# A change to a kernel

A Trainium2 kernel in raw Bass. Each change is traced through the code before it is run; then its result is given, and at the end why.

## The inputs

From the reference program:

~~~python
D_MODEL = 1024
BATCH = 1
SEQ = 256
DEPTH = 1
GRID_W = 64
D_MIX = D_MODEL
HEAD_DIM = 64
N_Q_HEADS = 8
N_KV_HEADS = 2
GQA_GROUP = N_Q_HEADS // N_KV_HEADS
ATTN_W = N_Q_HEADS * HEAD_DIM
KV_W = N_KV_HEADS * HEAD_DIM
LRU_W = D_MIX - ATTN_W
LRU_BLOCKS = 8
LRU_BW = LRU_W // LRU_BLOCKS
LRU_C = 8.0
CONV_W = 4
CONV_PAD_L = 2
ROPE_THETA = 10000.0
ROPE_HALF = HEAD_DIM // 2
Q_BLOCK = 128
N_EXPERTS = 32
TOP_K = 4
D_FF = D_MODEL
SWIGLU_ALPHA = 1.702
SWIGLU_LIMIT = 7.0
MOE_BLOCK = 256
NORM_EPS = 1e-5
IN_W = ATTN_W + 2 * KV_W + 2 * LRU_W
DEPTH_2 = 2
MEM_LEN = 256
N_EVEN = (DEPTH_2 + 1) // 2
N_ODD = DEPTH_2 // 2
EPS = 1e-6
A_HEADS = 4
A_WIDTH = D_MODEL // 2
HEAD_DIM_2 = A_WIDTH // A_HEADS
IDX_HEADS = 16
IDX_DIM = 64
TOPK_MAX = 256
ROPE_THETA_2 = 500000.0
POOL_WINDOWS = (2, 4, 8, 16)
B_WIDTH = D_MODEL - A_WIDTH
POOL_GROUP = B_WIDTH // len(POOL_WINDOWS)
AB_SIZES = (A_WIDTH, A_WIDTH, A_WIDTH, B_WIDTH, IDX_HEADS * IDX_DIM, IDX_HEADS, IDX_DIM)
C_HEADS = 4
def setup_inputs(seed=0):
    out = dict(first_inputs(seed))
    for name, value in second_inputs(seed + 1).items():
        if name != "x":
            out[name + "_2"] = value
    return out
def setup_inputs(seed=0):
    import zlib
    import numpy as np
    out = dict(_drawn_inputs(seed))
    spreads = {}
    factors = {'b_gate': 7.039,
     'b_up': 8.0,
     'b_down': 6.932,
     'norm_cross_2': 8.0,
     'norm_mem_2': 5.876,
     'a_q_norm_2': 8.0,
     'a_k_norm_2': 8.0,
     'conv_b_in_2': 5.544,
     'conv_dw_b_2': 3.117,
     'conv_ln_b_2': 6.406,
     'cross_q_norm_2': 8.0,
     'cross_k_norm_2': 8.0}
    for name, (base, spread) in spreads.items():
        noise = np.random.default_rng([zlib.crc32(name.encode()), seed]).standard_normal(out[name].shape)
        drawn = base * np.exp(spread * noise) if base else spread * noise
        out[name] = __import__('jax').numpy.asarray(drawn.astype(out[name].dtype))
    for name, factor in factors.items():
        out[name] = (out[name] * factor).astype(out[name].dtype)
    return out
~~~

## The kernel

This version passes the check below. Parts that the changes do not touch are left out, as marked.

~~~python
from contextlib import ExitStack
import numpy as np
import concourse.bass as bass
from concourse import mybir
F32 = mybir.dt.float32
I32 = mybir.dt.int32
ALU = mybir.AluOpType
ACT = mybir.ActivationFunctionType
AX = mybir.AxisListType.X
P = 128
T = 256
D = 1024
# ... lines 13 to 53 left out
    return loads_of(AT["moe"] + j)
VECS = [("norm1", 8), ("norm2", 8), ("final", 8), ("mix0", 8), ("mix1", 8), ("cross0", 8), ("cross1", 8),
        ("mem0", 8), ("mem1", 8), ("ffn0", 8), ("ffn1", 8), ("gq", 1), ("gk", 1), ("conv_w", 16),
        ("conv_b", 4), ("lru_b", 16), ("lam", 8), ("attn_g", 4), ("lru_g", 4), ("aq", 1), ("ak", 1),
        ("pool_scale", 4), ("cin_b", 16), ("dw", 8 * TAPS), ("dw_b", 8), ("ln_g", 8), ("ln_b", 8),
        ("cqg0", 2), ("cqg1", 2), ("ckg0", 2), ("ckg1", 2), ("eps5", 1), ("eps6", 1)]
VAT = {}
NV = 0
for _name, _n in VECS:
# ... lines 63 to 69 stand in the diff
for _name, _n in TABLES:
    TAT[_name] = NT
    NT += _n
RES = {1: 0, 3: 1, 4: 2, 5: 3, 6: 4, 7: 5}
STATS = (0, 2, 3, 5, 7, 9, 11, 13)
DEVS = (0, 2, 4, 8, 10, 12, 14, 16)
SCALED = {0: 0, 2: 1, 3: 2, 4: 3, 5: 4, 6: 5, 7: 6}
UNSCALED = {2: 0, 3: 2, 4: 3, 5: 4, 6: 5, 7: 6}
def stat_bank(n):
# ... lines 79 to 91 left out
    def link(self, ins):
        self.mark(ins)
        self.settle()
def build(nc, x, mem, stream, vecs, tables, moe_b, b_down, w_router, b_router, mem_kv, out):
    with ExitStack() as ctx:
        def sb(name, shape, dt=F32):
            return ctx.enter_context(nc.sbuf_tensor(name, shape, dt))
# ... lines 99 to 111 left out
        tsq = sb("tsq", [P, 2, 512])
        tv = sb("tv", [P, 2, 512])
# ... lines 114 to 132 left out
        PS = [ctx.enter_context(nc.psum_tensor(f"bank{i}", [P, 512], F32)) for i in range(8)]
        def V(name, i=0, n=1):
            return vec[:, VAT[name] + i:VAT[name] + i + n]
        def tb(name):
            return tab[:, TAT[name]:TAT[name] + dict(TABLES)[name]]
        def reg(a, *shape, rows=P):
            n = int(np.prod(shape))
            v = B[0:rows, a:a + n]
            if len(shape) == 2:
                return v.rearrange("p (a b) -> p a b", a=shape[0])
            if len(shape) == 3:
                return v.rearrange("p (a b c) -> p a b c", a=shape[0], b=shape[1])
            return v
        def two(bank):
            return PS[bank][:, :].rearrange("p (a t) -> p a t", a=2)
        def over(ap, n):
            return ap.unsqueeze(1).broadcast_to((P, n, ap.shape[-1]))
        def along(ap, n):
            return ap.unsqueeze(2).broadcast_to((ap.shape[0], ap.shape[1], n))
# ... lines 152 to 188 left out
        iqr = reg(0, 8, T)
        ikn = reg(2048, T)
        iw = reg(2560, 2, 16)
        dqk = reg(2592, 8, T)
        dv = reg(4640, 2, 512)
        up = reg(5664, 4, 272)
        w1 = reg(6752, 4, 272)
        w2 = reg(7840, 4, 272)
        mix = reg(9680, 8, T)
# ... lines 198 to 203 stand in the diff
        cqn = [reg(8192, 8, T), reg(0, 8, T)]
        co = [reg(10240, 8, T), reg(2048, 8, T)]
        rmem = reg(12304, T)
        def held(i, a):
            return ring[:, HELD + i, :].rearrange("p (a b) -> p a b", a=a)
        memT = held(0, 8)
        kst = [held(1, 8), ckn[1]]
        vst = [held(2, 2), cvt[1]]
        memn = held(3, 8)
# ... lines 213 to 227 left out
        kept = {8: (flat(xn)[:, 0:D], flat(xn)[:, D:2 * D]), 9: (flat(sq)[:, 0:D], flat(sq)[:, D:2 * D]),
                7: (flat(xg)[:, 0:D], flat(xg)[:, D:2 * D]), 10: (flat4(prob), flat4(pT)),
                11: (flat(tsq), flat(tv))}
        GATE_BANKS = (4, 5, 6, 7, 0, 1, 4, 5)
        hstd = [std[:, :], prob[:, 0, :, :].rearrange("p b t -> p (b t)"), prob[:, 1, 0, :]]
        landed = [sem(f"landed{s}") for s in range(RING)]
        names = """x_loaded consts_loaded router_loaded mem_loaded bd_loaded pads_ready units_done
            sq_ready stat_mm std_ready xn_ready res_ready dve_chain act_chain
            xg_ready ssum_ready rb_ready un_ready down_mm
            lam_exp lx_ready xc_ready qraw_ready qsq_ready vk_ready lgate_ready hstat_mm hstd_ready rot_mm
            qn_ready lru_mm lru_ev lgsq_ready m_ready mult_ready lru_ready
            score_mm nmax_ready exp_done probs_ready pT_mm pT_ready o_mm o_ready
# ... lines 240 to 247 stand in the diff
            f_sig f_h conv_sig hp_ready diag_ready dwc_mm cross_ready hc_pe hc_dve lnsum_mm lnd_ready lnsq_ready
            lnstd_ready lnz_ready lnsig_ready yc_ready out_stored""".split()
        S = {n: sem(n) for n in names}
        moe_sem_names = """sel_ready selg_ready selT_mm selT_ready xa_mm xgt_ready xs_mm xs_ready y_mm y_ready
            y_zero wscat_mm chain chain2
            g_mm g_ready u_mm u_ready tg_mm tu_mm sig_in sig_ready h_ready""".split()
        M = {n: sem(f"moe_{n}") for n in moe_sem_names}
        def nth(n, w):
            return 2 * n + (w + 1)
        block = ctx.enter_context(nc.Block())
        @block.sync
        def _(sp):
            for dst, src in ((vec, vecs), (xT, x)):
                sp.dma_start(dst[:], src).then_inc(S["x_loaded"], 16)
            sp.dma_start(tab[:, TAT["ident"]:TAT["ones"] + P], tables[:, TAT["ident"]:TAT["ones"] + P])\
                .then_inc(S["x_loaded"], 16)
            for u in range(HELD):
                if u == 2:
                    for lo, hi in ((0, TAT["ident"]), (TAT["ones"] + P, NT)):
# ... lines 267 to 270 left out
            for dst, src in ((wr, w_router), (br, b_router), (mbias, moe_b)):
                sp.dma_start(dst[:], src).then_inc(S["router_loaded"], 16)
# ... lines 273 to 321 left out
        def _(pool):
            pool.memset(lxp[:, :, 0:2], 0.0).then_inc(S["pads_ready"], 1)
            pool.memset(lxp[:, :, 258:260], 0.0).then_inc(S["pads_ready"], 1)
            pool.memset(kz[:, :, :], 0.0).then_inc(S["pads_ready"], 1)
# ... lines 326 to 331 left out
            pool.wait_ge(S["res_ready"], 4)
            pool.dma_start(bd[:, :], b_down).then_inc(S["bd_loaded"], 16)
            pool.memset(G[:, :, E:E + 1], 0.0).then_inc(S["pads_ready"], 1)
            pool.memset(key[:, :, E:E + 1], -1.0)
            pool.memset(key2[:, :, E:E + 1], -1.0).then_inc(S["pads_ready"], 1)
            pool.memset(lg[:, :, E:E + 4], 3.0e38).then_inc(S["pads_ready"], 1)
            pool.memset(yS[:, 0:256], 0.0).then_inc(M["y_zero"], 1)
            pool.memset(yS[:, 256:512], 0.0).then_inc(M["y_ready"], 1)
# ... lines 340 to 345 stand in the diff
            pool.wait_ge(S["res_ready"], 4 * 4)
            pool.memset(hp[:, :, 0:30], 0.0).then_inc(S["pads_ready"], 1)
            pool.wait_ge(S["mem_back"], 16)
            pool.wait_ge(S["xn_ready"], 4 * (SCALED[5] + 1))
            pool.wait_ge(S["units_done"], AT["conv_in"] + 1)
            pool.dma_start(xg[:, :, :], mem_kv[2].rearrange("p (a t) -> p a t", a=8)).then_inc(S["mem_back"], 16)
        @block.tensor
        def _(pe):
# ... lines 354 to 357 left out
            def stationary(u, dst, rhs, ready=None, after=None):
                await_unit(u)
                for m in range(2):
                    for k in range(C):
                        if ready is not None and m == 0:
                            pe.wait_ge(ready[0], ready[1] + k // ready[2] + 1)
                        mm = pe.matmul(dst[:, m, :], tile(u, m * C + k), rhs[:, k, :], start=(k == 0),
# ... lines 365 to 372 left out
            def stat(n):
                pe.wait_ge(S["ssum_ready"], n + 1)
                for b in range(2):
                    for c in range(2):
                        mm = pe.matmul(PS[stat_bank(n)][:, b:b + 1], sq[:, c, b * P:(b + 1) * P], tb("ones")[:, 0:1],
                                       start=(c == 0), stop=(c == 1))
                if n == 2:
                    for b in range(2):
                        mm = pe.matmul(PS[stat_bank(n)][:, 2 + b:3 + b], un[:, 0, b * P:(b + 1) * P],
                                       tb("ones")[:, 0:1], start=True, stop=True)
                mm.then_inc(S["stat_mm"], 1)
            def spread(n):
                pe.wait_ge(S["std_ready"], DEVS[n] + (4 if n == 2 else 2))
                for bank, src in ((4, nst), (7, nst2)) if n == 2 else ((stat_bank(n), nst),):
                    for b in range(2):
                        mm = pe.matmul(PS[bank][:, b * P:(b + 1) * P], src[:, b:b + 1].broadcast_to((P, P)),
                                       tb("ident"), start=True, stop=True)
                mm.then_inc(S["stat_mm"], 1)
            def first_unit(n, u, dst):
                stationary(u, dst, xg, gained(n), {(0, 7): lambda: stat(n), (1, 4): lambda: spread(n)})
# ... lines 393 to 409 left out
            def heads(first, count, score, output, fill=None, fill_sum=None, begun=False, turned=None):
# ... lines 411 to 414 left out
                def outputs(a):
# ... lines 416 to 419 left out
                    for kb in range(2):
                        for b in range(2):
                            mm = pe.transpose(bank[:, kb, b * P:(b + 1) * P],
                                              prob[:, a % 2, b, kb * P:(kb + 1) * P], tb("ident"))
                    mm.then_inc(S["pT_mm"], 1)
                    if turned:
                        turned(a)
# ... lines 427 to 446 left out
            for j in range(4):
                pe.wait_ge(S["msq_ready"], j + 1)
                for c in (2 * j, 2 * j + 1):
                    mm = pe.matmul(PS[7][:, 0:T], tb("ones"), kst[0][:, c, :], start=(c == 0), stop=(c == C - 1))
# ... lines 451 to 465 left out
            for j in range(2):
                pe.wait_ge(S["qsq_ready"], j + 1)
                pe.wait_ge(S["lru_ev"], j + 3)
                pe.matmul(PS[6 + j][:, :], tb("heads"), tsq[:, j, :], start=True, stop=True)\
                    .then_inc(S["hstat_mm"], 1)
                pe.wait_ge(S["qraw_ready"], j + 1)
                pe.matmul(two(2 + j), tb("rot1"), qg[:, 2 * j:2 * j + 2, :], start=True, stop=True)\
# ... lines 473 to 502 left out
            pe.matmul(PS[4][:, 0:T], tb("heads"), tsq[:, 0, 0:T], start=True, stop=True)\
                .then_inc(S["hstat_mm"], 1)
            pe.wait_ge(S["vk_ready"], 1)
            pe.matmul(PS[4][:, T:2 * T], tb("rot1"), qg[:, 4, :], start=True, stop=True)\
# ... lines 507 to 519 left out
            def group_sum(g, bank):
                pe.wait_ge(S["osq_ready"], 2 - g)
                for c in range(4):
                    mm = pe.matmul(bank[:, 0:T], tb("ones"), sq[:, 4 * g + c, :], start=(c == 0), stop=(c == 3))
# ... lines 524 to 530 left out
            def key_scales(l, i, bank):
                pe.wait_ge(S["krec_ready"], l + 1)
                for h in range(2):
                    for b in range(2):
                        at = 8 * l + 4 * i + 2 * h + b
                        mm = pe.matmul(PS[bank][:, h * T + b * P:h * T + (b + 1) * P],
                                       ksum[:, at:at + 1].broadcast_to((P, P)), tb("ident"), start=True, stop=True)
                mm.then_inc(S["kb_mm"], 1)
            def key_sums(l, j, bank, col):
# ... lines 540 to 544 left out
                for b in range(2):
                    for c in chunks:
                        mm = pe.matmul(PS[bank][:, col + b:col + b + 1],
                                       tsq[:, j % 2, c * T + b * P:c * T + (b + 1) * P],
                                       tb("ones")[:, 0:1], start=(c == 0), stop=(c == chunks[-1]))
                mm.then_inc(S["ksum_mm"], 1)
            def paired_scores(p):
# ... lines 552 to 555 left out
                for b in range(2):
                    for h in range(2):
                        rows = slice(64 * h, 64 * (h + 1))
# ... lines 559 to 562 left out
            def paired_outputs(p):
# ... lines 564 to 566 left out
                for kb in range(2):
                    for h in range(2):
                        rows = slice(64 * h, 64 * (h + 1))
# ... lines 570 to 574 left out
            for a in range(8):
# ... lines 576 to 579 left out
                for kb in range(2):
                    for b in range(2):
                        mm = pe.transpose(two(6 + a % 2)[:, kb, b * P:(b + 1) * P],
                                          prob[:, a % 2, b, kb * P:(kb + 1) * P], tb("ident"))
# ... lines 584 to 615 left out
            def tokens_major(g):
# ... lines 617 to 619 left out
                for c in range(4):
                    mm = pe.transpose(bank[:, c * P:(c + 1) * P],
                                      xg[:, 4 * (g % 2) + c, (g // 2) * P:(g // 2 + 1) * P], tb("ident"))
                mm.then_inc(S["tok_mm"], 1)
            def preload(chunks):
                for c in chunks:
                    pe.matmul(PS[c // 2][:, (c % 2) * T:(c % 2 + 1) * T], tb("ident"), xT[:, c, :],
# ... lines 627 to 631 left out
            pe.matmul(cp[:, 0, :], tb("before"), msk[:, 0, :], start=True, stop=True)
            for g, w in ((1, "before"), (2, "ones")):
                pe.matmul(cp[:, g, :], tb("ones"), msk[:, 0, :], start=True, stop=False)
# ... lines 635 to 639 left out
            def gates_major():
                pe.wait_ge(S["lg_ready"], 3)
                for tk in range(2):
                    mm = pe.transpose(PS[7][0:E, tk * P:(tk + 1) * P], G[:, tk, 0:E], tb("ident"))
# ... lines 644 to 652 left out
            def select_T(n, frees, bank):
                pe.wait_ge(M["selg_ready"], n + 1)
                for tk in range(2):
                    mm = pe.matmul(bank[:, tk * P:(tk + 1) * P], selg[:, tk, :], tb("ident"), start=True,
# ... lines 657 to 669 left out
            def turn_tokens(n, w):
                pe.wait_ge(M["xgt_ready"], nth(n, w))
                for c in range(4):
                    mm = pe.transpose(PS[5][:, c * P:(c + 1) * P], xgt[:, c * P:(c + 1) * P], tb("ident"))
                mm.then_inc(M["xs_mm"], 1)
            def scatter_halves(n, part):
                if part == 0:
                    pe.wait_ge(M["y_zero"], n + 1)
                for c in ((0, 4, 1, 5), (2, 6, 3, 7))[part]:
                    rows = slice(NARROW * (c // 4), NARROW * (c // 4 + 1))
# ... lines 680 to 688 left out
            def turn_wide(n, w, kind):
                pe.wait_ge(M[("g_ready", "u_ready")[kind]], nth(n, w))
# ... lines 691 to 694 left out
                for c in range(4):
                    mm = pe.transpose(PS[4 + (w ^ kind)][:, c * P:(c + 1) * P],
                                      (gA, uA)[kind][w][:, c * P:(c + 1) * P], tb("ident"))
                mm.then_inc(M[("tg_mm", "tu_mm")[kind]], 1)
            def turn(n, w, kind):
                pe.wait_ge(M[("g_ready", "u_ready")[kind]], nth(n, w))
# ... lines 701 to 703 left out
                for c in range(4):
                    mm = pe.transpose(PS[6 + kind][:, c * P:(c + 1) * P],
                                      (gA, uA)[kind][w][:, c * P:(c + 1) * P], tb("ident"))
# ... lines 707 to 834 left out
            pe.wait_ge(M["y_ready"], E + 1)
            pe.wait_ge(M["selT_ready"], E + 1)
            scatter_halves(E, 0)
            scatter_halves(E, 1)
            pe.br("pe_rest")
            pe.bass.switch_bb("pe_rest", parent=entry)
            pe.wait_ge(S["bd_loaded"], 16)
            for c in range(C):
                mm = pe.matmul(PS[c // 2][:, (c % 2) * T:(c % 2 + 1) * T], bd[:, c * P:(c + 1) * P], GT[:, :],
# ... lines 844 to 862 stand in the diff
                pe.wait_ge(S["xn_ready"], 4 * SCALED[2] + k // 2 + 1)
                pe.matmul(PS[5][:, 0:T], tile(u, k), xn[:, k, :], start=(k == 0), stop=(k == C - 1))
            for b in range(2):
                for k in range(C):
                    mm = pe.matmul(PS[5][:, T + 16 * b:T + 16 * b + 16], xn[:, k, b * P:(b + 1) * P],
# ... lines 868 to 879 stand in the diff
                    pe.wait_ge(S["relu_ready"], 2 * p - 2)
                for b in range(2):
                    keys = (b + 1) * P
                    for h in (2 * p, 2 * p + 1):
                        rows = slice(IDX * (h % 2), IDX * (h % 2 + 1))
                        mm = pe.matmul(two(INDEX_BANKS[h % 4])[:, b, 0:keys], iqr[rows, p, b * P:(b + 1) * P],
                                       ikn[rows, 0:keys], start=True, stop=True)
                        if b:
                            mm.then_inc(S["iscore_mm"], 1)
            for j in range(4):
                if j >= 2:
                    pe.wait_ge(S["dqk_ready"], j - 1)
                stationary((AT["dq"] + j), two(2 + j % 2), xn)
                for p in (2 * j, 2 * j + 1):
                    index_scores(p)
                pe.wait_ge(S["dsq_ready"], j + 1)
                if j:
# ... lines 897 to 905 stand in the diff
            for w in range(2):
                u = AT["dv"] + w
                await_unit(u)
                for kk in range(4):
                    for b in range(2):
                        k = 4 * w + kk
                        mm = pe.matmul(PS[6 + b][:, :], xn[:, k, b * P:(b + 1) * P],
                                       ring[:, slot_of(u), 512 * kk:512 * kk + 512],
# ... lines 914 to 917 left out
            pe.wait_ge(S["pooled_ready"], 4)
# ... lines 919 to 921 left out
            def score2(a, bank):
                pe.wait_ge(S["dqn_ready"], 4)
                h = a - 8
                for b in range(2):
                    mm = pe.matmul(bank[:, b, :], dqk[:, h, b * P:(b + 1) * P], dqk[:, 4 + h, :],
# ... lines 927 to 934 left out
            pe.wait_ge(S["dv_ready"], 2)
            def pooled_part(a):
                j = a - 8
                if j == 0:
                    pe.wait_ge(S["pool_mix"], 4)
# ... lines 940 to 942 left out
            heads(8, 4, score2, output2, pooled_part)
            for j in range(4):
                part_linear(AT["ab_out"] + j, j, mix, (0, 1, 2, 3), False, (S["o_ready"], 9) if j == 0 else None)
            def cross(l):
# ... lines 947 to 986 left out
                heads(first, 4, score, output, begun=True, turned=last_sum)
                output_linear(c_o, co[l], (S["o_ready"], first, 2))
            def head_sum(p, bank):
                pe.wait_ge(S["cqsum_ready"], p + 1)
                for b in range(2):
                    at = T + 2 * (p % 4) + b
                    mm = pe.matmul(bank[:, at:at + 1], tsq[:, p % 2, b * P:(b + 1) * P],
                                   tb("ones")[:, 0:1], start=True, stop=True)
# ... lines 995 to 1035 left out
            halves = slice(0, 64), slice(64, P)
# ... lines 1037 to 1043 left out
            def join_classes():
                pe.wait_ge(S["cross_ready"], 1)
                for h in range(2):
                    mm = pe.matmul(PS[4][halves[h], 0:T], tb("ident")[:, halves[1 - h]], crossed,
# ... lines 1048 to 1061 left out
            for i, c in enumerate((0, 1, 2, 3) + ON_PE + (4, 5, 6)):
# ... lines 1063 to 1066 left out
                mm = pe.matmul(PS[0][:, 0:T], tb("ones"), hc[:, c, :], start=(i == 0), stop=(i == C - 1))
# ... lines 1068 to 1070 left out
            for j in range(4):
                pe.wait_ge(S["lnsq_ready"], j + 1)
                for c in (2 * j, 2 * j + 1):
                    mm = pe.matmul(PS[1][:, 0:T], tb("ones"), sq[:, c, :], start=(c == 0), stop=(c == C - 1))
# ... lines 1075 to 1096 left out
        def _(act):
# ... lines 1098 to 1119 left out
            def await_first(n):
                act.wait_ge(S["un_ready"], UNSCALED[n] + 1)
            def heads(first, count, scale, src, evacuate, fill=None, fill_sum=None, copied=None):
                def exps(a):
# ... lines 1124 to 1127 left out
                    for b in range(2):
                        at = 2 * (a % 4) + b
                        e_ = f(prob[:, a % 2, b, :], src(a)[:, b, :], ACT.Exp,
# ... lines 1131 to 1152 left out
            act.wait_ge(S["pads_ready"], 3)
# ... lines 1154 to 1160 left out
            for j in range(2):
                act.wait_ge(S["units_done"], AT["q"] + j + 1)
                f(tsq[:, j, :], PS[2 + j][:, :], ACT.Square).then_inc(S["qsq_ready"], 1)
# ... lines 1164 to 1183 left out
            f(tsq[:, 0, 0:T], PS[5][:, 0:T], ACT.Square).then_inc(S["qsq_ready"], 1)
# ... lines 1185 to 1204 left out
            def key_chunk(l, j, bank):
# ... lines 1206 to 1208 left out
                f(tsq[:, j % 2, :], PS[bank][:, :], ACT.Square).then_inc(S["cksq_ready"], 1)
# ... lines 1210 to 1299 left out
            def halves(n):
                for kind in range(2):
                    name, dst = (("g", gA), ("u", uA))[kind]
                    act.wait_ge(M[f"{name}_mm"], nth(n, 0))
                    f(dst[0], PS[4 + kind][:, :], ACT.Copy).then_inc(M[f"{name}_ready"], 1)
                act.wait_ge(M["sig_in"], nth(n, 0))
                f(sg, ge[0], ACT.Sigmoid, scale=1.702).then_inc(M["sig_ready"], 1)
            def wide_halves(n):
# ... lines 1308 to 1313 left out
                for w in range(2):
                    act.wait_ge(M["u_mm"], nth(n, w))
                    f(uA[w], PS[6 + w][:, :], ACT.Copy).then_inc(M["u_ready"], 1)
            def act_pass(n, wide):
# ... lines 1318 to 1334 left out
                else:
# ... lines 1336 to 1339 left out
                    for name in ("g_ready", "u_ready", "sig_ready"):
# ... lines 1341 to 1364 left out
            act.wait_ge(S["pads_ready"], 7)
            act.wait_ge(S["units_done"], AT["ikiw"] + 1)
            f(tv[:, 0, 0:T], PS[5][:, 0:T], ACT.Copy).then_inc(S["iq_ready"], 1)
            f(iw[:, :, :], PS[5][:, T:T + 32].rearrange("p (a b) -> p a b", a=2), ACT.Copy, scale=1.0 / 32)\
                .then_inc(S["iw_ready"], 1)
            for j in range(2):
                act.wait_ge(S["units_done"], AT["iqb"] + j + 1)
                f(iqr[:, 4 + 2 * j:6 + 2 * j, :], two(2 + j), ACT.Copy).then_inc(S["iq_ready"], 1)
            def relu(h):
                act.wait_ge(S["iscore_mm"], h + 1)
                if h >= 2:
                    act.wait_ge(S["relu_used"], h - 1)
                bank = two(INDEX_BANKS[h % 4])
                f(rl[h % 2][:, 0, 0:P], bank[:, 0, 0:P], ACT.Relu)
                f(rl[h % 2][:, 1, :], bank[:, 1, :], ACT.Relu).then_inc(S["relu_ready"], 1)
            for j in range(4):
# ... lines 1381 to 1387 stand in the diff
                    .then_inc(S["dqk_ready"], 1)
                for h in range(4 * j, 4 * j + 4):
                    relu(h)
                act.wait_ge(S["dstat_mm"], j + 1)
                if j:
                    act.wait_ge(S["dqn_ready"], j)
                f(std[:, :], PS[4][:, :], ACT.Sqrt, scale=1.0 / P, bias=V("eps6")).then_inc(S["dstd_ready"], 1)
            for j in range(2):
                act.wait_ge(S["units_done"], AT["u"] + j + 1)
                f(up[:, 2 * j:2 * j + 2, 16:272], two(j), ACT.Copy).then_inc(S["u_ready"], 1)
            act.wait_ge(S["units_done"], AT["dv"] + 2)
            for b in range(2):
                f(dv[:, b, :], PS[6 + b][:, :], ACT.Copy).then_inc(S["dv_ready"], 1)
            act.wait_ge(S["relu_used"], 16)
            act.wait_ge(S["units_done"], AT["pool"] + 1)
            for g in range(4):
                f(mix[:, 4 + g, :], two(g // 2)[:, g % 2, :], ACT.Identity, scale=V("pool_scale", g))\
                    .then_inc(S["pool_mix"], 1)
            heads(8, 4, 1.0, lambda a: tv[:, a % 2, :].rearrange("p (b t) -> p b t", b=2),
                  lambda a, bank: f(mix[:, a - 8, :], bank[:, 0, :], ACT.Copy))
            def cross(l):
                first = 12 + 4 * l
                def query(j):
# ... lines 1411 to 1417 left out
                    src = un if j == 0 else two(j % 2)
                    f(tsq[:, p % 2, :].rearrange("p (a t) -> p a t", a=2), src[:, :, :], ACT.Square)\
                        .then_inc(S["cqsq_ready"], 1)
                    for c in range(2):
                        last = f(cqn[l][:, 2 * j + c, :], src[:, c, :], ACT.Identity,
# ... lines 1423 to 1436 left out
                heads(first, 4, rq, lambda a: two(2 + a % 2),
# ... lines 1438 to 1452 left out
            for h in range(2):
                chain.mark(f(fold[64 * h:64 * (h + 1), :], tb("ident")[64 * h:64 * (h + 1), 64 * h:64 * (h + 1)], ACT.Copy))
# ... lines 1455 to 1501 left out
        def _(dve):
# ... lines 1503 to 1534 left out
            def normalize(n):
                dve.wait_ge(S["xg_ready"], C * n + C)
                dve.wait_ge(S["rb_ready"], SCALED[n] + 1)
                for j in range(4):
                    tt(xn[:, 2 * j:2 * j + 2, :], xg[:, 2 * j:2 * j + 2, :], over(rb[:, :], 2), ALU.mult)\
                        .then_inc(S["xn_ready"], 1)
            def scale_first(u, bank, dst, done):
                dve.wait_ge(S["units_done"], u + 1)
                tt(dst, two(bank), over(rb[:, :], 2), ALU.mult).then_inc(done, 1)
            def norm(n, gain, u, bank):
                rescale(n)
                scale_first(u, bank, un[:, :, :], S["un_ready"])
# ... lines 1547 to 1553 left out
            def heads(first, count, scale, between=None, sparse=False, paired=False):
                def maxima(a):
# ... lines 1556 to 1561 left out
                    if sparse:
                        src = tv[:, a % 2, :].rearrange("p (b t) -> p b t", b=2)
                        link(stt(src, bank, scale, pen[:, :, :], ALU.mult, ALU.add))
                        bank = src
# ... lines 1566 to 1607 left out
            dve.wait_ge(S["pads_ready"], 3)
# ... lines 1609 to 1624 left out
            dve.wait_ge(S["pads_ready"], 3)
# ... lines 1626 to 1634 left out
            def rotated(src, rot, n, dst, cos, sin):
                link(tt(tv[:, 0, 0:n * T].rearrange("p (a t) -> p a t", a=n), src, over(tb(cos), n), ALU.mult))
                link(tt(tv[:, 1, 0:n * T].rearrange("p (a t) -> p a t", a=n), rot, over(tb(sin), n), ALU.mult))
                return tt(dst, tv[:, 0, 0:n * T].rearrange("p (a t) -> p a t", a=n),
                          tv[:, 1, 0:n * T].rearrange("p (a t) -> p a t", a=n), ALU.add)
# ... lines 1640 to 1648 left out
            for j in range(2):
# ... lines 1650 to 1652 left out
                pair = qg[:, 2 * j:2 * j + 2, :]
                link(rotated(pair, two(2 + j), 2, pair, "cos1", "sin1"))
                tt(pair, pair, rinv[:, :].rearrange("p (a t) -> p a t", a=2), ALU.mult)\
# ... lines 1656 to 1660 left out
            link(rotated(qg[:, 4:5, :], PS[4][:, T:2 * T].unsqueeze(1), 1, qg[:, 4:5, :], "cos1", "sin1"))
# ... lines 1662 to 1670 left out
            link(tt(bt, bt, xc[:, :, :].unsqueeze(1).broadcast_to((P, 2, 4, T)), ALU.mult))
            dve.wait_ge(S["mult_ready"], 1)
            link(tt(ii[:, :, :], ii[:, :, :], th[:, :, :], ALU.mult))
            def add_chunks(p, done):
                tt(tsq[:, p % 2, 0:T], tsq[:, p % 2, 0:T], tsq[:, p % 2, T:2 * T], ALU.add).then_inc(done, 1)
# ... lines 1676 to 1695 left out
            def scale_group(g):
                dve.wait_ge(S["ostd_ready"], 2 - g)
                link(dve.reciprocal(rinv[:, T * g:T * (g + 1)], std[:, T * g:T * (g + 1)]))
                src, gain = ((at1, "attn_g"), (xc, "lru_g"))[g]
                for k in range(4):
                    stt(xn[:, 4 * g + k, :], src[:, k, :], V(gain, k), rinv[:, T * g:T * (g + 1)],
                        ALU.mult, ALU.mult).then_inc(S["mixed_ready"], 1)
            def key_reciprocals(l):
                dve.wait_ge(S["kstd_ready"], l + 1)
                part = ksum[:, 8 * l:8 * l + 8]
                dve.reciprocal(part, part).then_inc(S["krec_ready"], 1)
            def scale_keys(l, i, bank):
                dve.wait_ge(S["kb_mm"], 2 * l + i + 1)
                for h in range(2):
                    c = 4 * i + 2 * h
                    o = tt(kst[l][:, c:c + 2, :], kst[l][:, c:c + 2, :], over(PS[bank][:, h * T:(h + 1) * T], 2),
                           ALU.mult)
                o.then_inc(S["kn_ready"], 1)
            heads(0, 8, 0.125, between=lru_tail, paired=True)
# ... lines 1715 to 1724 left out
            dve.wait_ge(S["pads_ready"], 6)
# ... lines 1726 to 1733 left out
            ts(gs[:, 0:2].unsqueeze(2), m8[:, :, 0:1], -1.0, None, ALU.mult).then_inc(S["lg_ready"], 1)
# ... lines 1735 to 1748 left out
            link(tt(msk[:, :, :], msk[:, :, :], over(nar, 2), ALU.mult))
# ... lines 1750 to 1757 left out
            def select(n, e, b, general, step):
                io = tb("iota")[:, b * WIDE:(b + 1) * WIDE]
# ... lines 1760 to 1776 left out
            def swiglu(n, e, w, wide, step):
                shape = "p (k c h) -> p k c h"
                mb = mbias[:, bass.ds(e * 16, 16)].rearrange(shape, k=2, c=4)
# ... lines 1780 to 1782 left out
                def spread(v):
                    return v.unsqueeze(3).broadcast_to((P, 4, 1, WIDE) if wide else (P, 4, 2, NARROW))
# ... lines 1785 to 1858 left out
            link(dve.reciprocal(nst[:, :], nst[:, :]))
            link(tt(nst2[:, :], nst[:, :], nst[:, :], ALU.mult))
            tt(nst2[:, :], PS[stat_bank(2)][:, 2:4], nst2[:, :], ALU.mult).then_inc(S["std_ready"], 1)
            dve.wait_ge(S["std_ready"], DEVS[2] + 3)
            link(dve.reciprocal(nst2[:, :], nst2[:, :]))
            tt(nst2[:, :], nst2[:, :], nst[:, :], ALU.mult).then_inc(S["std_ready"], 1)
            normalize(2)
            for j in range(2):
                scale_first(AT["iqa"] + j, j, iqr[:, 2 * j:2 * j + 2, :], S["un_ready"])
# ... lines 1868 to 1893 stand in the diff
                for b in range(2):
                    to, src = sc[:, b, 0:(b + 1) * P], rl[h % 2][:, b, 0:(b + 1) * P]
                    if h == 0:
                        last = ts(to, src, iw[:, b, 0:1], None, ALU.mult)
                    else:
                        if b == 0:
                            dve.wait_ge(S["relu_used"], h)
                        last = stt(to, src, iw[:, b, h:h + 1], to, ALU.mult, ALU.add)
                last.then_inc(S["relu_used"], 1)
# ... lines 1903 to 1913 stand in the diff
            far = tb("far").rearrange("p (b t) -> p b t", b=2)
            mark(dve.memset(sc[:, 0, P:T], FAR))
            for b in range(2):
                keys = (b + 1) * P
                mark(tt(sc[:, b, 0:keys], sc[:, b, 0:keys], far[:, b, 0:keys], ALU.add))
            settle()
            for rnd in range(ROUNDS):
                for b in range(2):
# ... lines 1922 to 1930 left out
            dve.wait_ge(S["u_ready"], 2)
# ... lines 1932 to 1936 left out
            for g in range(4):
                w = w2 if g % 2 else w1
                mark(tt(iqt[:, 0, 16 * g:16 * g + 16], w[:, g, 16:32], rc[:, g, :], ALU.mult))
                link(stt(iqt[:, 1, :], w[:, g, 16:272], 0.5 ** (g + 1), up[:, g, 16:272], ALU.mult, ALU.subtract))
                mark(dve.tensor_copy(w1[:, g, 16:256], iqt[:, 1, 16:256]))
                tt(w1[:, g, 0:16], iqt[:, 0, 16 * g:16 * g + 16], up[:, g, 16:32], ALU.subtract)\
                    .then_inc(S["pooled_ready"], 1)
                dve.wait_ge(S["pooled_ready"], g + 1)
            heads(8, 4, float(P) ** -0.5, sparse=True)
            residual(AT["ab_out"], 3, "cross0")
            def cross(l):
# ... lines 1948 to 1964 left out
                heads(first, 4, rq, last_scale)
# ... lines 1966 to 1977 left out
                        dve.wait_ge(S["down_mm"], 3 * l + j + 1)
                    else:
                        dve.wait_ge(S["units_done"], AT[f"ffn{l}"] + 3 * NG)
                    tt(xT[:, 2 * j:2 * j + 2, :], two(j), xT[:, 2 * j:2 * j + 2, :], ALU.add)\
                        .then_inc(S["res_ready"], 1)
                    if l == 0:
                        gains(5, j, "mix1")
                        add_squares(5, j)
# ... lines 1986 to 1992 stand in the diff
                    .then_inc(S["hp_ready"], 1)
            gated(0)
            gated(1)
            steps, gates = 0, 2
            last = {}
            for group in ((0, 1), (2, 3), (4, 5, 6)):
                for t in range(TAPS):
                    for c in group:
# ... lines 2001 to 2021 left out
            for j in range(4):
                pair = hc[:, 2 * j:2 * j + 2, :]
                tt(pair, pair, over(rinv[:, 0:T], 2), ALU.subtract).then_inc(S["lnd_ready"], 1)
# ... lines 2025 to 2041 left out
def stationary_units(w):
    n = w.shape[1] // 256
    return w.reshape(C, P, n, 2, P).transpose(2, 1, 3, 0, 4).reshape(n, P, UNIT)
def row_units(w):
    kk = UNIT // w.shape[1]
    n = w.shape[0] // (P * kk)
    return w.reshape(n, kk, P, w.shape[1]).transpose(0, 2, 1, 3).reshape(n, P, UNIT)
def lay_out_stream(a):
    s = np.zeros((N_UNITS, P, UNIT), np.float32)
    def put(name, units):
        s[AT[name]:AT[name] + len(units)] = units
    w = a["w_in"][0]
    put("lru_x", stationary_units(w[:, 768:1280]))
    put("q", stationary_units(w[:, 0:512].reshape(D, 2, 4, 64).transpose(0, 2, 1, 3).reshape(D, 512)))
    put("kv", stationary_units(w[:, 512:768]))
    put("lru_gate", stationary_units(w[:, 1280:1792]))
    gates = s[AT["lru_w"]].reshape(P, 2, 2, 4, P)
    for kind, name in enumerate(("lru_wa", "lru_wi")):
        for d in range(2):
            for c in range(4):
                for h in range(2):
                    r = slice(64 * h, 64 * h + 64)
# ... lines 2064 to 2066 left out
    put("w_out", stationary_units(w))
# ... lines 2068 to 2072 left out
    put("dq", stationary_units(w[:, 0:512]))
    put("dk", stationary_units(w[:, 512:1024]))
    put("dv", row_units(w[:, 1024:1536]))
    put("u", stationary_units(w[:, 1536:2048]))
    queries = stationary_units(w[:, 2048:3072])
    put("iqa", queries[:2])
    put("iqb", queries[2:])
# ... lines 2080 to 2084 left out
    put("ab_out", stationary_units(a["w_out_ab_2"][0]))
    put("conv_in", stationary_units(a["conv_w_in_2"][0].reshape(D, 2, C, P).transpose(0, 2, 1, 3)
                                    .reshape(D, 2 * D)))
    put("conv_out", stationary_units(a["conv_w_out_2"][0]))
    for l in range(2):
        put(f"ck{l}", stationary_units(a["cross_wk_2"][l]))
        put(f"cv{l}", row_units(a["cross_wv_2"][l]))
        put(f"cq{l}", stationary_units(a["cross_wq_2"][l]))
        put(f"co{l}", stationary_units(a["cross_wo_2"][l]))
# ... lines 2094 to 2101 left out
def lay_out_vectors(a):
    v = np.zeros((P, NV), np.float32)
    def put(name, m):
        v[:, VAT[name]:VAT[name] + m.shape[1]] = m
    for name, value in (("norm1", a["norm1_g"][0]), ("norm2", a["norm2_g"][0]), ("final", a["final_g"]),
# ... lines 2107 to 2121 left out
        put(name, columns(value))
    put("conv_w", a["conv_w"][0].reshape(4, 4, P).transpose(2, 1, 0).reshape(P, 16))
    put("dw", a["conv_dw_w_2"][0].reshape(TAPS, C, P).transpose(2, 1, 0).reshape(P, C * TAPS))
# ... lines 2125 to 2127 left out
def rotary(heads_at, half, inv, positions):
    cos, sin, rot = np.ones((P, T), np.float32), np.zeros((P, T), np.float32), np.zeros((P, P), np.float32)
    for start, pos in zip(heads_at, positions):
        ang = inv[:, None].astype(np.float32) * pos[None, :].astype(np.float32)
        for i in range(half):
            lo, hi = start + i, start + half + i
            cos[lo] = cos[hi] = np.cos(ang[i])
            sin[lo] = sin[hi] = np.sin(ang[i])
            rot[hi, lo] = -1.0
            rot[lo, hi] = 1.0
    return cos, sin, rot
def lay_out_tables():
    t = np.zeros((P, NT), np.float32)
    def put(name, m):
        t[:, TAT[name]:TAT[name] + m.shape[1]] = m
    tok = np.arange(T)
    f = np.float32
    axial = f(10000.0) ** (-np.arange(16, dtype=f) / f(16))
    inv2 = f(500000.0) ** (-np.arange(16, dtype=f) * f(2.0) / f(32))
    inv3 = f(500000.0) ** (-np.arange(8, dtype=f) * f(2.0) / f(16))
    for n, (cos, sin, rot) in enumerate((rotary((0, 32, 64, 96), 16, axial, (tok // 64, tok % 64) * 2),
# ... lines 2149 to 2156 stand in the diff
    put("heads", (i[:, None] // 64 == i[None, :] // 64).astype(f))
    put("before", (i[:, None] < i[None, :]).astype(f))
    put("iota", np.broadcast_to(tok.astype(f), (P, T)))
    q = i[:, None, None] + P * np.arange(2)[None, :, None]
    put("far", np.where(tok[None, None, :] > q, f(FAR), f(0)).reshape(P, 2 * T))
    w = 2 ** np.arange(1, 5)[:, None]
    put("rcount", np.broadcast_to((f(1) / np.minimum(np.arange(16)[None, :] + 1, w).astype(f)).reshape(1, 64),
                                  (P, 64)))
    return t
def token_chunks(m):
    return np.ascontiguousarray(m[0].T.reshape(C, P, T).transpose(1, 0, 2))
def kernel(**inputs):
# ... lines 2169 to 2172 left out
    arrays = {
# ... lines 2174 to 2181 left out
        "b_router": np.ascontiguousarray(np.broadcast_to(a["b_router"][0], (P, E))),
    }
    nc = _bacc.Bacc("TRN2", target_bir_lowering=False, num_devices=1, dynamic_dma_scratch_size=4096)
    args = [nc.dram_tensor(f"in_{n}", v.shape, mybir.dt.from_np(v.dtype), kind="ExternalInput").ap()
# ... lines 2186 to 2192 left out
~~~

## The check

Each version is built for the chip and then run in the instruction-level simulator with its race detector on. The run must end, and the outputs must be finite and agree with the reference within bounds. A version can fail by a data race, a semaphore race, a deadlock, NaN or inf, wrong values, a read of memory that it has not written, or a refusal by the build. The simulator fills memory that was never written with NaN and refuses most reads of bytes that still belong to an earlier tile.

## Change 1, to the kernel above

~~~diff
--- before.py
+++ after.py
@@ -63,7 +63,7 @@
     VAT[_name] = NV
     NV += _n
 TABLES = [("cos1", T), ("sin1", T), ("cos2", T), ("sin2", T), ("cos3", T), ("sin3", T), ("rot1", P),
-          ("rot2", P), ("rot3", P), ("ident", P), ("ones", P), ("heads", P), ("before", P), ("iota", T),
+          ("ident", P), ("ones", P), ("heads", P), ("before", P), ("iota", T),
           ("far", 2 * T), ("rcount", 64)]
 TAT = {}
 NT = 0
@@ -198,6 +198,9 @@
         iqt = reg(9680, 2, T)
         rl = [reg(9680 + 512 * s, 2, T) for s in range(2)]
         sc = reg(11728, 2, T)
+        irot = [reg(a, 2, T) for a in (4640, 5152, 3616, 4128)]
+        irot_key = reg(8928, T)
+        drot = [reg(6752 + 512 * j, 2, T) for j in range(4)]
         pen = reg(8928, 2, T)
         ckn = [reg(4096, 8, T), reg(8192, 8, T)]
         cvt = [reg(6144, 2, D), reg(10240, 2, D)]
@@ -240,8 +243,8 @@
             osq_ready ostat_mm ostd_ready mixed_ready cv_mm
             rout_mm lg_ready gex_ready mask_ready cnt_mm flag_ready tok_mm tok_ready
             gt_mm gt_ready moe_mm xmoe_ready kept_loaded
-            iq_ready iqrot_mm iqrot_read iqn_ready iw_ready iscore_mm relu_ready relu_used
-            dqk_ready dsq_ready dstat_mm dstd_ready drot_mm dqn_ready dv_ready u_ready pooled_ready pool_mix
+            iq_ready irot_in iqn_ready iw_ready iscore_mm relu_ready relu_used
+            dqk_ready dsq_ready dstat_mm dstd_ready drot_in dqn_ready dv_ready u_ready pooled_ready pool_mix
             msq_ready mstat_mm mstd_ready memn_ready ck_raw cksq_ready kstd_ready krec_ready kb_mm kn_ready
             cv_ready k_spilled v_spilled kv_back mem_back ksum_mm cq_raw cqsq_ready cqstat_mm cqstd_ready
             cksum_ready cqsum_ready
@@ -340,6 +343,31 @@
             pool.memset(selgT, 0.0).then_inc(M["selT_ready"], 1)
             pool.wait_ge(S["xmoe_ready"], 4)
             pool.memset(up[:, :, 0:16], 0.0).then_inc(S["pads_ready"], 1)
+            for r in irot:
+                pool.memset(r, 0.0)
+            pool.memset(irot_key, 0.0).then_inc(S["pads_ready"], 1)
+            def swap_index(i, dst, src):
+                pool.wait_ge(S["irot_in"], 64 * i)
+                for g in (0, 8, 64, 72):
+                    h = g ^ 8
+                    pool.dma_start(dst[g:g + 8], src[h:h + 8]).then_inc(S["irot_in"], 16)
+            pool.wait_ge(S["pads_ready"], 8)
+            pool.wait_ge(S["un_ready"], UNSCALED[2] + 1)
+            swap_index(0, irot[0], iqr[:, 0:2, :])
+            pool.wait_ge(S["un_ready"], UNSCALED[2] + 2)
+            swap_index(1, irot[1], iqr[:, 2:4, :])
+            pool.wait_ge(S["iq_ready"], 1)
+            swap_index(2, irot_key, tv[:, 0, 0:T])
+            pool.wait_ge(S["iq_ready"], 2)
+            swap_index(3, irot[2], iqr[:, 4:6, :])
+            pool.wait_ge(S["iq_ready"], 3)
+            swap_index(4, irot[3], iqr[:, 6:8, :])
+            for j in range(4):
+                pool.wait_ge(S["dqk_ready"], j + 1)
+                pool.wait_ge(S["drot_in"], 32 * j)
+                for g in (0, 16):
+                    h = g ^ 16
+                    pool.dma_start(drot[j][g:g + 16], dqk[h:h + 16, 2 * j:2 * j + 2, :]).then_inc(S["drot_in"], 16)
             pool.wait_ge(S["o_ready"], 12)
             pool.dma_start(ckn[0][:, :, :], mem_kv[0].rearrange("p (a t) -> p a t", a=8)).then_inc(S["kv_back"], 16)
             pool.dma_start(cvt[0][:, :, :], mem_kv[1].rearrange("p (a t) -> p a t", a=2)).then_inc(S["kv_back"], 16)
@@ -844,19 +872,8 @@
                                start=False, stop=True, skip_group_check=True)
                 if c % 2:
                     mm.then_inc(S["moe_mm"], 1)
-            def turn_index(i, bank, rhs):
-                if i < 2:
-                    pe.wait_ge(S["un_ready"], UNSCALED[2] + i + 1)
-                else:
-                    pe.wait_ge(S["iq_ready"], i - 1)
-                    pe.wait_ge(S["iqrot_read"], i - 1)
-                dst = two(bank) if len(rhs.shape) == 3 else PS[bank][:, 0:T]
-                pe.matmul(dst, tb("rot3"), rhs, start=True, stop=True).then_inc(S["iqrot_mm"], 1)
-            def index_pair(j):
-                return iqr[:, 2 * j:2 * j + 2, :]
             stationary(AT["iqa"], two(0), xg, gained(2), {(0, 7): lambda: stat(2)})
             stationary(AT["iqa"] + 1, two(1), xg, None, {(0, 1): lambda: spread(2)})
-            turn_index(0, 6, index_pair(0))
             u = AT["ikiw"]
             await_unit(u)
             for k in range(C):
@@ -868,12 +885,8 @@
                                    ring[:, slot_of(u), C * P + 16 * k:C * P + 16 * k + 16],
                                    start=(k == 0), stop=(k == C - 1))
             mm.then_inc(S["units_done"], 1)
-            turn_index(1, 7, index_pair(1))
             stationary(AT["iqb"], two(2), xn)
-            turn_index(2, 6, tv[:, 0, 0:T])
             stationary(AT["iqb"] + 1, two(3), xn)
-            turn_index(3, 7, index_pair(2))
-            turn_index(4, 6, index_pair(3))
             def index_scores(p):
                 pe.wait_ge(S["iqn_ready"], 5)
                 if p >= 2:
@@ -897,9 +910,6 @@
                     pe.wait_ge(S["dqn_ready"], j)
                 pe.matmul(PS[4][:, :], tb("ones"), tsq[:, j % 2, :], start=True, stop=True)\
                     .then_inc(S["dstat_mm"], 1)
-                pe.wait_ge(S["dqk_ready"], j + 1)
-                pe.matmul(two(5), tb("rot2"), dqk[:, 2 * j:2 * j + 2, :], start=True, stop=True)\
-                    .then_inc(S["drot_mm"], 1)
             pe.wait_ge(S["relu_ready"], 16)
             for j in range(2):
                 stationary(AT["u"] + j, two(j), xn)
@@ -1381,7 +1391,7 @@
                 act.wait_ge(S["units_done"], AT["dq"] + j + 1)
                 if j >= 2:
                     act.wait_ge(S["dstat_mm"], j - 1)
-                if j == 0:
+                if j == 1:
                     act.wait_ge(S["iqn_ready"], 5)
                 f(tsq[:, j % 2, :], PS[2 + j % 2][:, :], ACT.Square).then_inc(S["dsq_ready"], 1)
                 f(dqk[:, 2 * j:2 * j + 2, :], two(2 + j % 2), ACT.Identity, scale=V("aq" if j < 2 else "ak"))\
@@ -1868,26 +1878,26 @@
             for k in range(C):
                 mark(stt(xT[:, k, :], xT[:, k, :], V("final", k), PS[4][:, 0:T], ALU.mult, ALU.mult))
             settle()
-            def index_rotary(i, j, bank):
-                dve.wait_ge(S["iqrot_mm"], i + 1)
-                if i:
-                    dve.wait_ge(S["iqn_ready"], i)
-                pair = iqr[:, 2 * j:2 * j + 2, :]
-                turned = tsq[:, 0, :].rearrange("p (a t) -> p a t", a=2)
-                link(tt(iqt[:, :, :], pair, over(tb("cos3"), 2), ALU.mult))
-                tt(turned, two(bank), over(tb("sin3"), 2), ALU.mult).then_inc(S["iqrot_read"], 1)
-                dve.wait_ge(S["iqrot_read"], i + 1)
-                tt(pair, iqt[:, :, :], turned, ALU.add).then_inc(S["iqn_ready"], 1)
-            index_rotary(0, 0, 6)
-            index_rotary(1, 1, 7)
-            dve.wait_ge(S["iqrot_mm"], 3)
-            dve.wait_ge(S["iqn_ready"], 2)
-            link(tt(iqt[:, 0, :], tv[:, 0, 0:T], tb("cos3"), ALU.mult))
-            tt(iqt[:, 1, :], PS[6][:, 0:T], tb("sin3"), ALU.mult).then_inc(S["iqrot_read"], 1)
-            dve.wait_ge(S["iqrot_read"], 3)
-            tt(ikn[:, :], iqt[:, 0, :], iqt[:, 1, :], ALU.add).then_inc(S["iqn_ready"], 1)
-            index_rotary(3, 2, 7)
-            index_rotary(4, 3, 6)
+            def index_rotary(i, src, rot, dst):
+                n = 2 if len(src.shape) == 3 else 1
+                cos, sin = (over(tb("cos3"), 2), over(tb("sin3"), 2)) if n == 2 else (tb("cos3"), tb("sin3"))
+                part = iqt[:, :, :] if n == 2 else iqt[:, 0, :]
+                link(tt(part, src, cos, ALU.mult))
+                dve.wait_ge(S["irot_in"], 64 * (i + 1))
+                link(tt(rot, rot, sin, ALU.mult))
+                tt(dst, part, rot, ALU.add).then_inc(S["iqn_ready"], 1)
+                dve.wait_ge(S["iqn_ready"], i + 1)
+            def index_pair(j):
+                return iqr[:, 2 * j:2 * j + 2, :]
+            dve.wait_ge(S["un_ready"], UNSCALED[2] + 2)
+            index_rotary(0, index_pair(0), irot[0], index_pair(0))
+            index_rotary(1, index_pair(1), irot[1], index_pair(1))
+            dve.wait_ge(S["iq_ready"], 1)
+            index_rotary(2, tv[:, 0, 0:T], irot_key, ikn[:, :])
+            dve.wait_ge(S["iq_ready"], 2)
+            index_rotary(3, index_pair(2), irot[2], index_pair(2))
+            dve.wait_ge(S["iq_ready"], 3)
+            index_rotary(4, index_pair(3), irot[3], index_pair(3))
             dve.wait_ge(S["iw_ready"], 1)
             def add_index(h):
                 dve.wait_ge(S["relu_ready"], h + 1)
@@ -1903,11 +1913,17 @@
             for j in range(4):
                 for h in range(4 * j, 4 * j + 4):
                     add_index(h)
-                dve.wait_ge(S["drot_mm"], j + 1)
+                pair = dqk[:, 2 * j:2 * j + 2, :]
+                low = slice(0, 32)
+                cos, sin = (tb(name)[low].unsqueeze(1).broadcast_to((32, 2, T)) for name in ("cos2", "sin2"))
+                straight = tv[low, 0, :].rearrange("p (a t) -> p a t", a=2)
+                dve.wait_ge(S["dqk_ready"], j + 1)
+                link(tt(straight, pair[low], cos, ALU.mult))
+                dve.wait_ge(S["drot_in"], 32 * (j + 1))
+                link(tt(drot[j][low], drot[j][low], sin, ALU.mult))
+                link(tt(pair[low], straight, drot[j][low], ALU.add))
                 dve.wait_ge(S["dstd_ready"], j + 1)
                 link(dve.reciprocal(rinv[:, :], std[:, :]))
-                pair = dqk[:, 2 * j:2 * j + 2, :]
-                link(rotated(pair, two(5), 2, pair, "cos2", "sin2"))
                 tt(pair, pair, rinv[:, :].rearrange("p (a t) -> p a t", a=2), ALU.mult)\
                     .then_inc(S["dqn_ready"], 1)
             dve.wait_ge(S["relu_used"], 16)
@@ -1986,7 +2002,7 @@
             cross(0)
             ffn(0)
             norm(5, "mix1", AT["conv_in"], 0)
-            dve.wait_ge(S["pads_ready"], 8)
+            dve.wait_ge(S["pads_ready"], 9)
             def gated(j):
                 dve.wait_ge(S["conv_sig"], j + 1)
                 stt(hp[:, j, 30:30 + T], two(j % 4)[:, 0, :] if j else un[:, 0, :], V("cin_b", j), csg[:, j % 2, :], ALU.add, ALU.mult)\
@@ -2149,8 +2165,9 @@
                                          rotary((0,), 16, inv2, (tok,)),
                                          rotary((0, 64), 8, inv3, (tok, tok))), 1):
         put(f"cos{n}", cos)
-        put(f"sin{n}", sin)
-        put(f"rot{n}", rot)
+        put(f"sin{n}", sin if n == 1 else sin * rot.sum(0)[:, None])
+        if n == 1:
+            put("rot1", rot)
     i = np.arange(P)
     put("ident", np.eye(P, dtype=f))
     put("ones", np.ones((P, P), f))
~~~

### Trace

1. The diff, hunk by hunk.
 - TABLES drops `rot2` and `rot3`; offsets from `ident` on shift.
 - New views are `irot` (B at 4640, 5152, 3616, 4128, 512 columns each), `irot_key` (8928, 256) and `drot` (6752 + 512j).
 - `iqrot_mm`, `iqrot_read` and `drot_mm` go; `irot_in` and `drot_in` come.
 - Pool gets memsets, five index swaps by DMA and four `drot` swaps.
 - PE loses `turn_index` 0 to 4 (banks 6, 7) and the `rot2` matmul (bank 5).
 - ACT moves the `iqn_ready` 5 wait from j == 0 to j == 1.
 - DVE rewrites both rotaries, and `pads_ready` 8 becomes 9 before `gated`.
 - `sin2` and `sin3` take the rotation's sign.

2. Tables. `rot[hi, lo] = -1.0` and `rot[lo, hi] = 1.0`, so the old product gave out[lo] = -x[hi] and out[hi] = x[lo]. `rot.sum(0)` is -1 at lo, +1 at hi and 0 elsewhere, so `sin * rot.sum(0)[:, None]` times swapped rows gives the same values. The printed loads use `TAT["ident"]` and `TAT["ones"] + P`, which follow the new list. The values agree.

3. Index swap. Half is 8, with heads at 0 and 64. For g = 0, 8, 64, 72, `g ^ 8` is 8, 0, 72, 64. All 32 rotated rows are filled. The other rows are read by `tt(rot, rot, sin, ...)`, and Pool's memset to 0.0 wrote them first. For the heads rotary, half is 16 and rows 0 to 31 are swapped by `g ^ 16`. DVE touches only `low`, so the unwritten rows of `drot` are never read. There cos2 = 1 and sin2 = 0 above row 32, so skipping those rows is right.

4. `pads_ready` counts. ACT already waits for 7 after the `up` memset, so the `irot_key` memset makes 8 and `hp` makes 9. Pool waits for 8 before its DMAs, which covers the last memset. Could an earlier `irot` memset be unordered? Each goes ahead of the last one in the queue. The existing `key` memset, which has no increment of its own before `key2`, has the same shape. The Trainium skill's GPSIMD page says that consecutive Pool instructions are no barrier between cores, but an instruction completes only when all eight cores signal, and each core takes its share in order. The increment on the last memset therefore covers the earlier ones.

5. `irot_in`. Pool waits for 64*i before swap i, then issues four DMAs of 16. DVE waits for 64*(i+1): 64 at i = 0, 192 at i = 2, 320 at i = 4. Only swap i's DMAs can fill that range, so no partial mixture satisfies the wait. `drot_in` works alike with 32*j and 32*(j+1): 32 first, 128 last.

6. Sources. Swap 0 waits for `un_ready` UNSCALED[2]+1 = 1 and swap 1 for 2. Swap 2 waits for `iq_ready` 1 (tv), swap 3 for 2 (`iqr[:, 4:6]`), swap 4 for 3. DVE overwrites the pair only after `irot_in`, so the DMA's read is over. DVE waits for the same producers before its cosine product. Its read-after-writes are closed by `link`, and the next rotary's overwrite of `iqt` by `iqn_ready` i + 1.

7. Overlays. `irot[2]` is 3616..4128 and equals `dqk[:, 4:6]`; `irot[3]` is 4128..4640 and equals `dqk[:, 6:8]`. ACT writes those at j = 2 and 3, after waiting `iqn_ready` 5 at j = 1, so DVE's last reads are done. At j = 0 it writes 2592..3104, which no `irot` view covers. `irot[0]` and `irot[1]` share `dv`, which ACT writes later still. `drot` ends at 8800, below `irot_key` at 8928. The pooling writes to w1 and w2 come later on DVE, after its `drot_in` waits.

8. Is the moved ACT wait needed at j = 0? The old sine product used `tsq[:, 0, :]`; the new one uses `irot`, so that clash is gone. `rl[0]` at 9680 lies on `iqt`, but `relu(0)` waits for `iscore_mm`, which follows PE's `iqn_ready` 5. DVE's `straight` writes `tv[low, 0, :]` after swap 2 has finished with tv. This closes.

9. The removed PE blocks took waits with them. `turn_index(0)` and `(1)` carried `un_ready`. `turn_index(2)` carried `iq_ready` 1 and `iqrot_read` 1, `(3)` carried `iq_ready` 2 and `iqrot_read` 2, and `(4)` carried `iq_ready` 3 and `iqrot_read` 3. Which bank reuse did each guard?
 - Banks 0 and 1, read by DVE `scale_first`: the index scores that follow wait for `iqn_ready` 5, so any of them on those banks is ordered.
 - Bank 5, read by ACT for tv and `iw`: later scores are ordered through `iqn_ready` 5, which needs `iq_ready` 3.
 - Bank 4, read by DVE for xT: it precedes the rotaries, hence `iqn_ready` 5.
 - Bank 3: `stationary(dq + 1, two(3))` at j = 1 follows `index_scores(0)`, which waits for `iqn_ready` 5, hence `iq_ready` 3.

10. Bank 2. PE now runs `stationary(AT["iqb"], two(2), xn)`, then `stationary(AT["iqb"] + 1, two(3), xn)`, then the loop's j = 0. The loop has `if j >= 2: pe.wait_ge(S["dqk_ready"], j - 1)`, skipped at j = 0, then `stationary((AT["dq"] + j), two(2 + j % 2), xn)` with bank 2 and no `ready`. ACT reads bank 2 in `f(iqr[:, 4:6, :], two(2 + j), ACT.Copy).then_inc(S["iq_ready"], 1)` at j = 0, raising `iq_ready` to 2. Formerly `turn_index(3)` waited for `iq_ready` 2 before PE reached unit dq. Now PE's first wait that implies it is `iqn_ready` 5 in `index_scores`, after the bank 2 writes.

11. Could something else order them? ACT waits on `units_done` from iqb, which orders the write before the read but not the read before the next write. Operand xn was complete long before, through `xn_ready`. `await_unit` of dq depends on the loaded weights. Its lines and SP's are left out, but a slot is freed by PE using it, and nothing printed ties a load to `iq_ready`. Sixteen matmuls to bank 3 lie between, which only makes an actual overlap unlikely. The PSUM page requires engines to be kept apart by semaphore per bank × quadrant, and elapsed time is no such guard.

12. Remaining places. `gated` waits for 9, matching `hp`. The deleted `drot_mm` read of dqk is replaced by Pool DMAs waiting on `dqk_ready` j + 1. Pool's sequence waits only for work that does not depend on its later steps, so no cycle appears. DMA operands are in SBUF, and every swapped slice uses dim 0 for partitions.

13. Weighing. The arithmetic, counts and overlays hold. The one fault found is that PE's first dq matmul overwrites PSUM bank 2 with no order against ACT's copy of the first iqb unit. The code leaves it unordered on every schedule, so a race detector should report it unless an unseen SP wait supplies the order. The forecast is a data race.

Verdict before the run: it fails with a data race (chance of passing: 17 in 100).

### Result

The version failed with a data race.

~~~text
PsumBankConflict: PSUM bank conflict (core 0): PE WRITE(bank2) and the earlier Activation READ(bank2) both use PSUM bank 2, partitions 0-31, and nothing orders them: the earlier instruction is Activation instruction #411 and engine PE is only synchronized with Activation instructions through #408.
Prior Instruction I-6062 : ACT Activation wait:S[units_done]>=408 out=[dt.float32@B_set+1024:[[12560, 128], [1, 512]]] in=[dt.float32@bank2_set:[[512, 128], [1, 512]], 0, 1, 0] func=ActivationFunctionType.Copy  update:S[iq_ready]++1
Current Instruction I-2149 :  PE Matmult wait:S[landed9]>=528 out=[dt.float32@bank2_set:[[512, 128], [1, 256]]] in=[dt.float32@xn_set:[[2048, 128], [1, 256]], dt.float32@ring_set+18432:[[24576, 128], [1, 128]]] start_tensor_calc=True stop_tensor_calc=False tile_size=(128, 128) tile_position=(0, 0) 
~~~

## Trying a fix

Step 10 found this fault: Activation #411 is the `iq_ready` copy reading bank2, and I-2149 is the first dq matmul writing it, while PE has synchronized only through #408. Removing `turn_index(3)` dropped `iq_ready` 2; PE must regain that wait before dq.

~~~diff
--- before.py
+++ after.py
@@ -888,4 +888,5 @@
             stationary(AT["iqb"], two(2), xn)
             stationary(AT["iqb"] + 1, two(3), xn)
+            pe.wait_ge(S["iq_ready"], 2)
             def index_scores(p):
                 pe.wait_ge(S["iqn_ready"], 5)
~~~

`iq_ready` 2 is raised by the copy that reads bank 2, so the first dq matmul now follows it. That copy needs only the first iqb unit, already issued, so no cycle appears. Bank 3 stays guarded by `iqn_ready` 5 in `index_scores(0)`, ahead of `dq + 1`. Counts and space are unchanged. The remaining risk is a second race that the first one hid, likely around the new Pool memsets or swaps over reused columns of B; it weighs less than the closed order. Chance of passing: 82 in 100.

The patched version passed the check.

The pass confirms that `iq_ready` 2 closes the bank 2 order in the simulator; the patched version was not run on a chip. It cures the fault and gives up only the overlap of the first dq matmuls with that copy and with what stands before it in ACT's queue. No change hunk was tested alone. "That copy needs only the first iqb unit" is false: ACT's queue first waits for `pads_ready` 7 and the `ikiw` unit. Neither needs dq, so no cycle follows.

## Why change 1 failed

The deciding rule is in the Trainium skill's PSUM page: two engines on one bank × quadrant must be ordered. Before the change two waits protected these lines: `iq_ready` 2 in `turn_index(3)`, and 3 in `turn_index(4)`, which implies it; the change removed both. By that page a collision raises an error and corrupts reads, and a late copy would read overwritten data. A chip is exposed too (not run), though sixteen matmuls in between make an actual overlap timing-dependent.

The trace in hindsight. The forecast was right. Step 10 decided it, after step 9 listed the waits lost with `turn_index`. Step 9's list omits the removed `pe.wait_ge(S["dqk_ready"], j + 1)`. The loop's `dqk_ready` j - 1 and the later `relu_ready` 16 still order banks 2 and 3 there. Step 11 leaned on left-out lines for `await_unit` and the loads; the message settles that doubt, since even with its wait for the loaded weights the matmul was not ordered after the copy. The pass of the patched version supports the closures in steps 2 to 8 and 12 for the simulator only. `INDEX_BANKS` is not printed, but step 9's closures for banks 0, 1 and 5 do not need it: every index score follows the `iqn_ready` 5 wait, and the only matmuls between the `ikiw` unit and that wait write banks 2 and 3.

To carry over. When instructions that carried waits are removed from an engine's queue, list for each removed wait every reuse of a PSUM bank or an SBUF buffer that it guarded. Then find an order that still implies it before the next conflicting access, especially on first loop trips that skip their own wait.
